# A change to a kernel

A Trainium2 kernel in raw Bass. Each change is traced through the code before it is run; then its result is given, and at the end why.

## The inputs

From the reference program:

~~~python
D_MODEL = 1024
BATCH = 1
SEQ = 1024
DEPTH = 1
HEAD_DIM = 64
N_SB_HEADS = 8
N_FOX_HEADS = 8
D_SB = N_SB_HEADS * HEAD_DIM
D_FOX = N_FOX_HEADS * HEAD_DIM
D_MIX = D_SB + D_FOX
D_IN = 3 * D_SB + 3 * D_FOX + D_MIX + N_FOX_HEADS
Q_BLOCK = 128
EPS = 1e-6
kernel_name = "hybrid_stickbreaking_fox_adaln"
_drawn_inputs = setup_inputs
def setup_inputs(seed: int = 0) -> dict:
    key = jax.random.key(seed)
    ks = jax.random.split(key, 12)
    x = jax.random.normal(ks[0], (BATCH, SEQ, D_MODEL), jnp.float32)
    c = jax.random.normal(ks[1], (BATCH, D_MODEL), jnp.float32)
    w_ada = jax.random.normal(ks[2], (DEPTH, D_MODEL, 3 * D_MODEL), jnp.float32) * (0.1 * D_MODEL ** -0.5)
    b_ada = jax.random.normal(ks[3], (DEPTH, 3 * D_MODEL), jnp.float32) * 0.02
    g_norm = 1.0 + 0.02 * jax.random.normal(ks[4], (DEPTH, D_MODEL), jnp.float32)
    w_in = jax.random.normal(ks[5], (DEPTH, D_MODEL, D_IN), jnp.float32) * (D_MODEL ** -0.5)
    b_f = (jnp.linspace(1.0, 6.0, N_FOX_HEADS, dtype=jnp.float32)[None, :]
           + 0.1 * jax.random.normal(ks[6], (DEPTH, N_FOX_HEADS), jnp.float32))
    g_grp = 1.0 + 0.02 * jax.random.normal(ks[7], (DEPTH, D_MIX), jnp.float32)
    w_out = jax.random.normal(ks[8], (DEPTH, D_MIX, D_MODEL), jnp.float32) * (D_MIX ** -0.5)
    g_final = 1.0 + 0.02 * jax.random.normal(ks[9], (D_MODEL,), jnp.float32)
    return {"x": x, "c": c, "w_ada": w_ada, "b_ada": b_ada, "g_norm": g_norm,
            "w_in": w_in, "b_f": b_f, "g_grp": g_grp, "w_out": w_out, "g_final": g_final}
def setup_inputs(seed=0):
    import zlib
    import numpy as np
    out = dict(_drawn_inputs(seed))
    spreads = {}
    factors = {'g_norm': 3.303, 'g_grp': 5.587, 'g_final': 2.848}
    for name, (base, spread) in spreads.items():
        noise = np.random.default_rng([zlib.crc32(name.encode()), seed]).standard_normal(out[name].shape)
        drawn = base * np.exp(spread * noise) if base else spread * noise
        out[name] = __import__('jax').numpy.asarray(drawn.astype(out[name].dtype))
    for name, factor in factors.items():
        out[name] = (out[name] * factor).astype(out[name].dtype)
    return out
~~~

## The kernel

This version passes the check below. Parts that the changes do not touch are left out, as marked.

~~~python
from contextlib import ExitStack
import numpy as np
import concourse.bass as bass
from concourse import mybir
def hybrid_trunk_kernel(nc, x, x_t, c, w_ada_t, const_cols, w_blocks, w_f, w_out, g_final, identity, out):
    fp32 = mybir.dt.float32
    fp32r = mybir.dt.float32r
    bf16 = mybir.dt.bfloat16
    ALU = mybir.AluOpType
    ACT = mybir.ActivationFunctionType
    P = 128
    SEQ, D = x.shape
    HD = 64
    DC = D // P
    TB = SEQ // P
    HALF = 512
    NHALF = SEQ // HALF
    N_TYPE = 512
    PAIRS = 2 * N_TYPE // P
    STEPS = 2 * TB
    UNITS = PAIRS * STEPS
# ... lines 22 to 44 left out
    N_FIRST = 4
    F_LO = 32
    units = [(p, kind, h) for h in range(NHALF) for p, kind in blocks[:N_FIRST]]
# ... lines 48 to 55 left out
    first_pieces = [(0, 0), (0, 1), (0, 2)]
    for d in range(3, DC):
        first_pieces += [(1, d - 3), (0, d)]
    first_pieces += [(1, d) for d in range(DC - 3, DC)]
    all_units = list(range(UNITS))
    S_PIECE = numbered([(g, j) for g in all_units for j in range(len(pieces(g)))])
    SB_PIECE = numbered([(g, j) for g in all_units if is_sb(g) for j in range(len(pieces(g)))])
    FX_PIECE = numbered([(g, j) for g in all_units if not is_sb(g) for j in range(len(pieces(g)))])
# ... lines 64 to 71 stand in the diff
    for g in all_units + [UNITS]:
        p, i = g // STEPS, g % STEPS
        if g < UNITS and i == V_STEPS[0] and p + 1 < PAIRS:
# ... lines 75 to 81 stand in the diff
    T_ITEM = numbered(t_items)
    T_HI = numbered([e for e in t_items if e[0] != "SS"])
    LO_UNITS = numbered([u for u in units if u[1] != "v"])
    LAST = PAIRS - 1
# ... lines 86 to 103 left out
    x_tiles = x.rearrange("(t p) d -> t p d", p=P)
# ... lines 105 to 108 left out
    with ctx:
        def sb(name, shape, dt=fp32):
            return ctx.enter_context(nc.sbuf_tensor(name, shape, dt))
        def sem(name):
            return ctx.enter_context(nc.semaphore(name))
        y_dram = nc.dram_tensor("y_scratch", (PAIRS, P, SEQ), fp32, kind="Internal").ap()
        y_split_dram = nc.dram_tensor("y_split_scratch", (PAIRS, P, 2, SEQ), fp32, kind="Internal").ap()
        w_split_dram = nc.dram_tensor("w_split_scratch", (NHALF, 2, P, DC, HALF), fp32, kind="Internal").ap()
        c_dram = nc.dram_tensor("forget_scratch", (8, SEQ), fp32, kind="Internal").ap()
# ... lines 118 to 124 stand in the diff
        w_lo = sb("w_lo", [P, 2, DC, P], fp32r)
        def sb_with_early(name, shape, early_shapes):
            base = (nc.sbuf_base + 31) // 32 * 32
            whole = sb(name, shape, fp32r)
            size = 4
            for n in shape[1:]:
                size *= n
            assert nc.sbuf_base == base + size
            early, at = [], base
            for i, early_shape in enumerate(early_shapes):
                early.append(nc.alloc_sbuf_tensor_at(f"{name}_early{i}", early_shape, fp32, offset=at))
# ... lines 136 to 141 stand in the diff
        pt_lo, (roots,) = sb_with_early("pt_lo", [P, TB, 2 * P], [[P, 2, HALF]])
        work = sb("work", [P, 9, SEQ])
        U = [work[:, 0, :], work[:, 1, :]]
        R = [work[:, 2, :], work[:, 3, :]]
        CUM = [work[:, 4, :], work[:, 5, :]]
# ... lines 147 to 152 stand in the diff
        ident = sb("ident", [P, P])
        ident_bf = sb("ident_bf", [P, P], bf16)
        mask_f = sb("mask_f", [P, 2, P])
        mask_bf = sb("mask_bf", [P, 2, P], bf16)
        ones_square = sb("ones", [P, P])
        ones = ones_square[:, 0:1]
        small = sb("small", [P, 192])
# ... lines 160 to 165 left out
        ss_x = small[:, 72:80]
        rms_v = small[:, 80:96]
# ... lines 168 to 170 left out
        ss_o = small[:, 144:160]
# ... lines 172 to 178 left out
        psum = ctx.enter_context(nc.psum_tensor("psum", [P, 8, 512], fp32))
        PROJ = [psum[:, i, :] for i in range(8)]
        SCORE = [psum[:, 2, :], psum[:, 3, :], psum[:, 4, :]]
        TRANS = [psum[:, 5, :], psum[:, 6, :]]
# ... lines 183 to 190 stand in the diff
        s_xscaled = sem("s_xscaled")
        s_wa = [sem(f"s_wa{i}") for i in range(9)]
# ... lines 193 to 202 left out
        s_hlo = sem("s_hlo")
# ... lines 204 to 214 left out
        s_plo = sem("s_plo")
# ... lines 216 to 227 left out
        s_t = sem("s_t")
        s_thi = sem("s_thi")
        s_tfree = sem("s_tfree")
        s_pv = sem("s_pv")
# ... lines 232 to 237 stand in the diff
        s_ylo = sem("s_ylo")
        s_grow = sem("s_grow")
# ... lines 240 to 248 left out
        s_ypl = [sem(f"s_ypl{i}") for i in range(PAIRS - 2)]
# ... lines 250 to 265 left out
        s_xr = [sem(f"s_xr{i}") for i in range(TB)]
        s_store = [sem(f"s_store{i}") for i in range(TB)]
# ... lines 268 to 274 stand in the diff
        def x_room(th, d):
            return x_late[:, d:d + 2, :] if th else work[:, d // 2, :].rearrange("p (a n) -> p a n", a=2)
        def raw_of(b):
            return (w_raw[:], w_early[:, 0], w_early[:, 1], w_f_raw[:])[b] if b < N_FIRST else w_raw[:]
# ... lines 279 to 300 left out
        SQUARES = U[0]
# ... lines 302 to 318 left out
        def _(sp):
# ... lines 320 to 332 left out
            def load_x(th, j):
                sp.dma_start(x_room(th, 2 * j),
                             x_t[th, 2 * j:2 * j + 2].rearrange("c p n -> p c n")).then_inc(s_x[4 * th + j], 16)
            for j in range(4):
                load_x(0, j)
            for n in range(2):
# ... lines 339 to 349 stand in the diff
                load_ada(n)
# ... lines 351 to 393 left out
            def load_x_again(n):
                if n == 0:
                    sp.wait_ge(s_ylo, Y_SPLIT[LAST - 1])
                    for slot in range(2):
# ... lines 398 to 404 stand in the diff
                    sp.wait_ge(s_zst[n - 5], 16)
                sp.dma_start(Z[n], x_tiles[sb_tiles[n]]).then_inc(s_xr[n], 16)
# ... lines 407 to 410 left out
            for g in range(UNITS):
# ... lines 412 to 447 left out
                if i == (3 if p else FORGET_AT + 2) and p % 2 == 0:
                    if p >= 2:
                        sp.wait_ge(s_logit, FX_PIECE[p * STEPS - 1, 1])
# ... lines 451 to 455 left out
            sp.wait_ge(s_logit, FX_PIECE[UNITS - 1, 1])
# ... lines 457 to 463 stand in the diff
            load_z(2)
# ... lines 465 to 469 left out
        def _(pool):
            nc.gpsimd.memset(mask_f[:], 0.0).then_inc(s_mask, 1)
            nc.gpsimd.memset(w_parts(N_FIRST - 1)[0].bitcast(fp32), 0.0).then_inc(s_fzero, 1)
# ... lines 473 to 532 left out
            def sb_probs(g):
                n = (g % TB + 1) * P
                pool.wait_ge(s_scan, SB_UNIT[g])
                nc.gpsimd.tensor_tensor(U[g % 2][:, 0:n - 1], U[g % 2][:, 0:n - 1], R[g % 2][:, 1:n],
                                        ALU.mult).then_inc(s_prob, 1)
            def fx_probs(g):
                n = (g % TB + 1) * P
                pool.wait_ge(s_inv, FX_UNIT[g])
                nc.gpsimd.tensor_scalar(U[g % 2][:, 0:n], U[g % 2][:, 0:n], row_inv[:, g % 2:g % 2 + 1], 1.0,
                                        ALU.mult, ALU.mult).then_inc(s_prob, 1)
            def gate_pair(p):
# ... lines 544 to 552 stand in the diff
            for g in range(UNITS):
                p, i = g // STEPS, g % STEPS
                if g + 1 < UNITS and not is_sb(g + 1):
                    fx_probs(g + 1)
                if g + 2 < UNITS and is_sb(g + 2):
# ... lines 558 to 565 stand in the diff
                before = (p, i - 1)
# ... lines 567 to 570 left out
                if (p, i) == (LAST - 1, STEPS - 2):
                    pool.wait_ge(s_score, S_PIECE[LAST * STEPS - 1, 1])
# ... lines 573 to 576 left out
                if p == LAST:
# ... lines 578 to 592 left out
                    if i == 12:
                        pool.wait_ge(s_score, S_PIECE[LAST * STEPS + TB - 1, 1])
                        load_y_parts(5)
            pool.wait_ge(s_pvd, GROUPS)
            pool.wait_ge(s_t, T_ITEM["T", UNITS - 1, 1])
            nc.gpsimd.tensor_tensor(SQUARES, O_T, O_T, ALU.mult).then_inc(s_sq, 1)
        @block.scalar
        def _(act):
            act.dma_start(ident[:], identity).then_inc(s_id, 16)
# ... lines 602 to 604 left out
            act.wait_ge(s_c, 16)
# ... lines 606 to 619 stand in the diff
            def roots_down(h):
                act.wait_ge(s_rdown, h + 1)
                nc.scalar.activation(roots[:, h, :], psum[:, ROOT_BANK[h], :], ACT.Copy).then_inc(s_rall, 1)
# ... lines 623 to 632 left out
            def h_piece(n):
                th, d = first_pieces[n]
# ... lines 635 to 637 left out
            def proj_out(u, first=True, second=True):
                p, kind, th = units[u]
# ... lines 640 to 654 left out
                if kind == "q":
                    nc.scalar.activation(stacks[0:HD, st, 0, 0, cols], bank[0:HD, :], ACT.Copy, scale=SCALE)
# ... lines 657 to 664 stand in the diff
                        act.wait_ge(s_wlo, len(blocks))
# ... lines 666 to 672 left out
            def scores_out(g):
                for j, (a, e) in enumerate(pieces(g)):
                    if is_sb(g):
# ... lines 676 to 678 left out
                        if j == 0 and g >= 2:
                            act.wait_ge(s_t, T_ITEM["T", g - 2, len(tgroups(g - 2)) - 1])
# ... lines 681 to 684 left out
                if not is_sb(g):
                    n = (g % TB + 1) * P
                    act.wait_ge(s_max, FX_UNIT[g])
                    nc.scalar.activation(U[g % 2][:, 0:n], U[g % 2][:, 0:n], ACT.Exp, bias=neg_max[:, g % 2:g % 2 + 1],
                                         accum_out=row_sum[:, g % 2:g % 2 + 1]).then_inc(s_exp, 1)
            def values_out(q):
                a = (q // (TB // 2)) % 2
                act.wait_ge(s_pv, q + 1)
                if q >= 2:
# ... lines 694 to 699 stand in the diff
                if (p, j) == (1, 0):
                    act.wait_ge(s_ada, 3 * DC)
                bank = TRANS[(n - 1) % 2].rearrange("p (b d) -> p b d", d=P)
                for a in range(2):
                    last = nc.scalar.activation(v_stack[:, p % 2, a, 4 * j:4 * j + 4, 0:HD],
                                                bank[:, :, a * HD:(a + 1) * HD], ACT.Copy)
                last.then_inc(s_thi, 1)
            def pt_out(g):
                for j, (a, e) in enumerate(tgroups(g)):
                    n = T_ITEM["T", g, j]
                    act.wait_ge(s_t, n)
# ... lines 711 to 718 left out
            def last_squares():
                assert D == 2 ** (2 * (D.bit_length() // 2))
                t = TB - 1
                for half, done, sums in ((0, s_finh, ss_x[:, t:t + 1]), (1, s_fin, ss_last)):
                    act.wait_ge(done, 1 if half == 0 else TB)
                    place = (t % 2) * D + half * HALF
                    nc.scalar.activation(pt_hi[:].rearrange("p a n -> p (a n)")[:, place:place + HALF],
                                         RES[t][:, half * HALF:(half + 1) * HALF], ACT.Square, scale=D ** -0.5,
                                         accum_out=sums).then_inc(s_fsq, 1)
# ... lines 728 to 730 left out
            def final_square(t):
                act.wait_ge(s_fin, t + 1)
                nc.scalar.activation(pt_hi[:].rearrange("p a n -> p (a n)")[:, (t % 2) * D:(t % 2 + 1) * D], RES[t],
                                     ACT.Square, accum_out=ss_x[:, t:t + 1]).then_inc(s_fsq, 1)
                act.wait_ge(s_rv, 5 + t)
# ... lines 736 to 752 stand in the diff
                proj_out(u)
            def forget_sums():
                act.wait_ge(s_plo, LO_UNITS[-1, "f", 1])
# ... lines 756 to 758 left out
                act.wait_ge(s_fa, 2)
# ... lines 760 to 778 stand in the diff
                if g == FORGET_AT:
                    forget_sums()
                scores_first = g + 2 < UNITS and is_sb(g + 2)
                if scores_first:
                    scores_out(g + 2)
                if i % 2 == 1 and u < len(units):
# ... lines 785 to 791 left out
            nc.scalar.activation(rms_s[:, TB:2 * TB], rms_v[:, TB:2 * TB], ACT.Sqrt).then_inc(s_rs, 1)
# ... lines 793 to 803 left out
        def _(dve):
            refined = [0]
            def inverse_root(y, v, s, t, number):
# ... lines 807 to 810 left out
                nc.vector.tensor_tensor(t, y, y, ALU.mult).then_inc(s_rn, 1)
                dve.wait_ge(s_rn, steps + 2)
                nc.vector.tensor_tensor(t, t, v, ALU.mult).then_inc(s_rn, 1)
                dve.wait_ge(s_rn, steps + 3)
                nc.vector.tensor_scalar(t, t, -0.5, 1.5, ALU.mult, ALU.add).then_inc(s_rn, 1)
                dve.wait_ge(s_rn, steps + 4)
                nc.vector.tensor_tensor(y, y, t, ALU.mult).then_inc(s_rn, 1)
                dve.wait_ge(s_rn, steps + 5)
                refined[0] += 5
# ... lines 820 to 832 stand in the diff
            nc.vector.memset(ss_o, 0.0).then_inc(s_ones, 1)
            dve.wait_ge(s_id, 16)
            nc.vector.tensor_copy(ident_bf[:], ident[:]).then_inc(s_maskb, 1)
# ... lines 836 to 838 left out
            nc.vector.tensor_tensor(CUM[0], CUM[0], CUM[1], ALU.mult).then_inc(s_cact, 1)
            dve.wait_ge(s_cact, 1)
            def ada_column(n):
# ... lines 842 to 844 left out
                nc.vector.tensor_tensor_reduce(out=stage, in0=stage, in1=CUM[0], scale=1.0, scalar=0.0,
                                               op0=ALU.mult, op1=ALU.add,
                                               accum_out=ada[:, col:col + 1]).then_inc(s_ada, 1)
            def norm_columns(d):
                dve.wait_ge(s_ada, 2 * d + 2)
                nc.vector.tensor_tensor(ada[:, d:d + 1], ada[:, d:d + 1], b_ada_sb[:, d:d + 1], ALU.add)
                nc.vector.scalar_tensor_tensor(out=a_cols[:, d:d + 1], in0=ada[:, DC + d:DC + d + 1],
                                               scalar=b_ada_sb[:, DC + d:DC + d + 1], in1=g_norm_sb[:, d:d + 1],
                                               op0=ALU.add, op1=ALU.mult).then_inc(s_acol, 1)
            dve.wait_ge(s_const, 16)
            nc.vector.tensor_scalar(b_ada_sb[:, DC:2 * DC], b_ada_sb[:, DC:2 * DC], 1.0, None,
                                    ALU.add).then_inc(s_b1, 1)
            dve.wait_ge(s_b1, 1)
            def scale_x(n):
                th, d = first_pieces[n]
                dve.wait_ge(s_rall, th + 1)
                dve.wait_ge(s_acol, d + 1)
                if n >= 2:
                    dve.wait_ge(s_hlo, n - 1)
                nc.vector.scalar_tensor_tensor(out=spare[:, n % 2, :], in0=x_tile(th, d), scalar=a_cols[:, d:d + 1],
                                               in1=roots[:, th, :], op0=ALU.mult, op1=ALU.mult).then_inc(s_xscaled, 1)
            def h_lo_piece(n):
                th, d = first_pieces[n]
                dve.wait_ge(s_hhi, n + 1)
                cols = slice(th * HALF, (th + 1) * HALF)
                nc.vector.scalar_tensor_tensor(out=h_lo[:, d, cols], in0=spare[:, n % 2, :], scalar=ada[:, d:d + 1],
                                               in1=h_hi[:, d, cols].bitcast(fp32), op0=ALU.add,
                                               op1=ALU.subtract).then_inc(s_hlo, 1)
            def proj_out(u, first=True, second=True):
                p, kind, th = units[u]
# ... lines 875 to 879 left out
                if kind == "k":
                    for a in range(2):
                        if a == 0 and first or a == 1 and second:
# ... lines 883 to 886 left out
                            for half in range(2):
                                last = nc.vector.tensor_tensor(
# ... lines 889 to 896 left out
                if kind == "q":
                    for a in range(2):
                        last = nc.vector.scalar_tensor_tensor(
# ... lines 900 to 911 left out
            def scores_out(g):
# ... lines 913 to 926 left out
                for j, (a, e) in enumerate(pieces(g)):
                    dve.wait_ge(s_score, S_PIECE[g, j])
                    nc.vector.tensor_tensor_reduce(
                        out=U[slot][:, a:e], in0=SCORE[(S_PIECE[g, j] - 1) % 3][:, 0:e - a],
                        in1=CUM[unit(g)[1]][:, a:e], scale=1.0, scalar=LOWEST, op0=ALU.add, op1=ALU.max,
                        accum_out=row_max[:, 2 * slot + j:2 * slot + j + 1]).then_inc(s_logit, 1)
# ... lines 933 to 938 left out
            def values_out(q):
                a = (q // (TB // 2)) % 2
# ... lines 941 to 947 stand in the diff
                n = T_ITEM["V", p, j]
                dve.wait_ge(s_thi, T_HI["V", p, j])
                bank = TRANS[(n - 1) % 2].rearrange("p (b d) -> p b d", d=P)
                for a in range(2):
                    last = nc.vector.tensor_tensor(v_stack[:, p % 2, a, 4 * j:4 * j + 4, HD:P],
# ... lines 953 to 955 left out
                last.then_inc(s_tfree, 1)
# ... lines 957 to 963 stand in the diff
                                        ALU.add).then_inc(s_tfree, 1)
            def pt_out(g):
                for j, (a, e) in enumerate(tgroups(g)):
                    n = T_ITEM["T", g, j]
# ... lines 968 to 970 left out
                    nc.vector.tensor_tensor(pt_lo[:, a:e, q0:q0 + P], bank, pt_hi[:, a:e, q0:q0 + P].bitcast(fp32),
                                            ALU.subtract).then_inc(s_tfree, 1)
# ... lines 973 to 980 left out
            def forget_sums():
# ... lines 982 to 984 left out
                nc.vector.tensor_scalar(G_T[0:8, :], G_T[0:8, :], -1.0, bf_neg, ALU.mult, ALU.add).then_inc(s_f, 1)
# ... lines 986 to 989 left out
                nc.vector.tensor_tensor_scan(CUM[0][0:8, :], G_T[0:8, :], CUM[1][0:8, :], 0.0, ALU.add,
                                             ALU.add).then_inc(s_f, 1)
# ... lines 992 to 997 left out
            def columns(d):
# ... lines 999 to 1024 stand in the diff
                p, i = g // STEPS, g % STEPS
                if g + 1 < UNITS and not is_sb(g + 1):
                    inverse_sum(g + 1)
                u = 2 * N_FIRST + 8 * p + i // 2
# ... lines 1029 to 1039 left out
                if p == 0 and i == GATE_FROM + DC:
                    dve.wait_ge(s_ada, 3 * DC)
# ... lines 1042 to 1053 stand in the diff
                    forget_sums()
                if p == LAST and i == 1:
                    dve.wait_ge(s_y, LAST)
                    split_y(LAST - 1, G_T)
                if g + 2 < UNITS:
                    scores_out(g + 2)
                if i % 2 == 1 and u < len(units):
# ... lines 1061 to 1064 left out
            dve.wait_ge(s_pvd, GROUPS)
            dve.wait_ge(s_plo, LO_UNITS[LAST, "g", 1])
# ... lines 1067 to 1100 left out
            def final_norm(t):
# ... lines 1102 to 1104 left out
                for cols in [slice(0, D)] if t < TB - 1 else [slice(0, HALF), slice(HALF, D)]:
                    nc.vector.scalar_tensor_tensor(out=RES[t][:, cols], in0=RES[t][:, cols],
                                                   scalar=row_inv[:, slot:slot + 1], in1=CUM[1][:, cols],
                                                   op0=ALU.mult, op1=ALU.mult).then_inc(s_done, 1)
# ... lines 1109 to 1114 left out
                if t >= 1:
                    final_norm(t - 1)
# ... lines 1117 to 1133 stand in the diff
                cols = slice(th * HALF, (th + 1) * HALF)
                pe.wait_ge(s_hhi, n + 1)
                if (th, d) == (1, 0):
                    pe.wait_ge(s_rall, 2)
                last = None
                for b in range(N_FIRST):
                    u = N_FIRST * th + b
# ... lines 1141 to 1156 left out
            def proj(u, first, last_chunk):
                p, kind, th = units[u]
                b = block_no[p, kind]
                bank = PROJ[proj_bank(u)]
                cols = slice(th * HALF, (th + 1) * HALF)
                if first == 0:
                    pe.wait_ge(s_wlo, b + 1)
                    earlier = [v for v in range(u) if proj_bank(v) == proj_bank(u)]
                    if earlier:
                        before = units[earlier[-1]]
                        if before[1] == "v":
                            pe.wait_ge(s_phi, earlier[-1] + 1)
                        else:
                            pe.wait_ge(s_plo, LO_UNITS[before])
                for c_ in range(first, last_chunk):
                    hi, lo = (w[:, c_, :] for w in w_parts(b))
                    nc.tensor.matmul(bank, hi, h_hi[:, c_, cols], start=(c_ == 0), stop=False)
                    nc.tensor.matmul(bank, hi, h_lo[:, c_, cols], start=False, stop=False)
                    last = nc.tensor.matmul(bank, lo, h_hi[:, c_, cols], start=False, stop=(c_ == DC - 1))
                if last_chunk == DC:
                    last.then_inc(s_proj, 1)
            def scores(g):
# ... lines 1179 to 1186 left out
                for j, (c0, c1) in enumerate(pieces(g)):
# ... lines 1188 to 1197 left out
                    last = nc.tensor.matmul(bank[:, 0:c1 - c0], q, stacks[:, p % 2, a, 2, c0:c1], start=False,
                                            stop=not diagonal)
                    if diagonal:
                        last = nc.tensor.matmul(bank[:, c1 - c0 - P:c1 - c0], ident_bf[:],
                                                mask_bf[:, 0 if is_sb(g) else 1, :], start=False, stop=True)
                    last.then_inc(s_score, 1)
            def next_bank(item):
                n = T_ITEM[item]
                if n > 2:
                    pe.wait_ge(s_tfree, n - 2)
                return TRANS[(n - 1) % 2]
# ... lines 1209 to 1215 stand in the diff
                                               VT[:, (4 * j + k) * P:(4 * j + k + 1) * P], ident[:])
# ... lines 1217 to 1222 stand in the diff
                        last = nc.tensor.transpose(bank[:, (k - a) * P:(k - a + 1) * P],
# ... lines 1224 to 1232 stand in the diff
            def values(q):
                p, a, qb = unit(2 * q)
                g = 2 * q + 1
                pe.wait_ge(s_tfree, T_ITEM["T", g, len(tgroups(g)) - 1])
                if q == 0:
                    pe.wait_ge(s_phi, unit_no[0, "v", 1] + 1)
                if q >= 1:
                    pe.wait_ge(s_pvd, q)
                for k in range(qb + 2):
                    c0 = 0 if k <= qb else P
                    for n, src in enumerate((pt_hi, pt_lo)):
                        last = nc.tensor.matmul(OUT[:, c0:2 * P], v_stack[:, p % 2, a, k, :], src[:, k, c0:2 * P],
                                                start=(k == 0 and n == 0), stop=(k == qb + 1 and n == 1))
                last.then_inc(s_pv, 1)
            def out_products(bank, kind, t, half, pairs):
                for j in pairs:
# ... lines 1249 to 1252 left out
                    for k, (y_, w_) in enumerate(((yh, h_hi), (yh, h_lo), (yl, h_hi))):
                        last = nc.tensor.matmul(psum[:, bank, :], y_, w_[:, m, cols], start=(j == 0 and k == 0),
# ... lines 1255 to 1270 left out
            def fx_part(t, pairs):
# ... lines 1272 to 1281 left out
                if pairs[-1] == PAIRS // 2 - 1 and t == 0:
                    pe.wait_ge(s_ylo, Y_SPLIT[LAST])
                for half in range(2):
                    last = out_products(2 * (t % 4) + half, 1, t, half, pairs)
                    if t == TB - 1 and half == 0:
                        last.then_inc(s_oph, 1)
# ... lines 1288 to 1299 stand in the diff
            scores(0)
            scores(1)
            transpose_v(0, 0)
# ... lines 1303 to 1309 stand in the diff
                        sb_part(n)
                if i == V_STEPS[0] and p + 1 < PAIRS:
# ... lines 1312 to 1314 left out
                if g + 2 < UNITS:
# ... lines 1316 to 1324 stand in the diff
            fx_part(1, range(PAIRS // 2 - 1))
            sum_squares(LAST)
            for t in range(2):
                fx_part(t, [PAIRS // 2 - 1])
            pe.wait_ge(s_tfree, T_ITEM["SS", LAST, 0])
            for t in range(2, TB):
                fx_part(t, range(PAIRS // 2))
def kernel(x, c, w_ada, b_ada, g_norm, w_in, b_f, g_grp, w_out, g_final):
    import concourse.bacc as bacc
    from concourse.bass_utils import run_bass_kernel_spmd
    def columns(v):
        return np.ascontiguousarray(np.asarray(v).reshape(-1, 128).T)
# ... lines 1337 to 1347 left out
    arrays = {
# ... lines 1349 to 1355 left out
        "in_w_out": np.ascontiguousarray(np.asarray(w_out)[0]),
# ... lines 1357 to 1363 stand in the diff
    hybrid_trunk_kernel(nc, *args, out)
    got = run_bass_kernel_spmd(nc, [arrays], core_ids=[0])
    return got.results[0]["out_x"].reshape(batch, seq, d)
~~~

## The check

Each version is built for the chip and then run in the instruction-level simulator with its race detector on. The run must end, and the outputs must be finite and agree with the reference within bounds. A version can fail by a data race, a semaphore race, a deadlock, NaN or inf, wrong values, a read of memory that it has not written, or a refusal by the build. The simulator fills memory that was never written with NaN and refuses most reads of bytes that still belong to an earlier tile.

## Change 1, to the kernel above

~~~diff
--- before.py
+++ after.py
@@ -64,8 +64,9 @@
     SB_UNIT = numbered([g for g in all_units if is_sb(g)])
     FX_UNIT = numbered([g for g in all_units if not is_sb(g)])
     piece_list = list(S_PIECE)
-    def squares_step(p):
-        return 3 if p == PAIRS - 1 else 5
+    SUMS_AT = 4
+    def squares_added(p):
+        return max(0, p - 1)
     FORGET_AT = 9
     V_STEPS = [STEPS - 2, 2]
     t_items = [("V", 0, 0)]
@@ -75,7 +76,9 @@
             t_items.append(("V", p + 1, 0))
         if g < UNITS and i == V_STEPS[1]:
             t_items.append(("V", p, 1))
-        if g == UNITS or p >= 1 and i == squares_step(p):
+        if g < UNITS and (p, i) == (PAIRS - 1, SUMS_AT):
+            t_items += [("SS", p - 2, 0), ("SS", p - 1, 0)]
+        if g == UNITS:
             t_items.append(("SS", p - 1, 0))
         if g < UNITS:
             t_items += [("T", g, j) for j in range(len(tgroups(g)))]
@@ -118,7 +121,6 @@
         sb_dram = nc.dram_tensor("sb_out_scratch", (TB, P, D), fp32, kind="Internal").ap()
         gate_dram = nc.dram_tensor("gate_scratch", (1, D), fp32, kind="Internal").ap()
         h_hi = sb("h_hi", [P, DC, SEQ], fp32r)
-        h_lo = sb("h_lo", [P, DC, SEQ], fp32r)
         w_raw = sb("w_raw", [P, DC, P])
         w_f_raw = sb("w_f_raw", [P, DC, 8])
         w_hi = sb("w_hi", [P, 2, DC, P], fp32r)
@@ -136,6 +138,7 @@
                 at += 4 * int(np.prod(early_shape[1:]))
             assert at <= nc.sbuf_base
             return whole, early
+        h_lo, (_, x_rows) = sb_with_early("h_lo", [P, DC, SEQ], [[P, DC // 2, SEQ], [P, DC // 2, SEQ]])
         stacks, (w_early, ada_early) = sb_with_early("stacks", [P, 2, 2, 3, SEQ], [[P, 2, DC, P], [P, 3, SEQ]])
         v_stack, (x_late,) = sb_with_early("v_stack", [P, 2, 2, TB, P], [[P, DC, HALF]])
         pt_hi, (x_sq, root_diag) = sb_with_early("pt_hi", [P, TB, 2 * P], [[P, 2, HALF], [P, 2, HALF]])
@@ -147,6 +150,7 @@
         VT = work[:, 6, :]
         O_T = work[:, 7, :]
         G_T = work[:, 8, :]
+        sq_sum = sb("sq_sum", [P, 2, SEQ])
         spare = sb("spare", [P, 2, HALF])
         gate_half = spare[:, 0, :]
         o_shift = spare[:, 1, :].rearrange("p (s n) -> p s n", s=2)
@@ -183,8 +187,11 @@
         OUT = psum[:, 7, :]
         s_const = sem("s_const")
         s_x = [sem(f"s_x{i}") for i in range(TB)]
+        s_xrow = [sem(f"s_xrow{i}") for i in range(4)]
         s_xsq = sem("s_xsq")
+        s_xadd = sem("s_xadd")
         s_xsum = sem("s_xsum")
+        s_ssx = sem("s_ssx")
         s_diag = sem("s_diag")
         s_rdown = sem("s_rdown")
         s_rall = sem("s_rall")
@@ -232,6 +239,7 @@
         s_pvs = sem("s_pvs")
         s_pvd = sem("s_pvd")
         s_y = sem("s_y")
+        s_sqa = sem("s_sqa")
         s_sq = sem("s_sq")
         s_yst = sem("s_yst")
         s_yhi = sem("s_yhi")
@@ -268,7 +276,7 @@
         block = ctx.enter_context(nc.Block())
         def proj_bank(u):
             return (2, 3, 4, 5, 0, 1, 7, 6)[u] if u < 2 * N_FIRST else u % 2
-        SUM_BANK = (0, 7)
+        SUM_BANK = 0
         ROOT_BANK = (1, 6)
         def x_tile(th, d):
             return x_late[:, d, :] if th else work[:, d // 2, (d % 2) * HALF:(d % 2 + 1) * HALF]
@@ -339,11 +347,13 @@
                 load_ada(n)
             sp.dma_start(w_early[:, 0], w_block(0, "k")).then_inc(s_wearly[0], 16)
             sp.dma_start(w_early[:, 1], w_block(0, "v")).then_inc(s_wearly[1], 16)
-            for n in range(2, 4):
+            for t in range(4):
+                sp.dma_start(x_rows[:, t, :], x_tiles[4 + t]).then_inc(s_xrow[t], 16)
+            for n in range(2, 6):
                 load_ada(n)
             for j in range(4):
                 load_x(1, j)
-            for n in range(4, 2 * DC):
+            for n in range(6, 2 * DC):
                 load_ada(n)
             load_w(N_FIRST)
             for n in range(2 * DC, 2 * DC + LATE_SLOTS):
@@ -398,7 +408,7 @@
                         sp.wait_ge(s_jst[slot], 16 * len(range(slot, len(jobs), 2)))
                     sp.wait_ge(s_prob, LAST * STEPS)
                 if n == 3:
-                    sp.wait_ge(s_tfree, T_ITEM["SS", LAST - 1, 0])
+                    sp.wait_ge(s_sq, squares_added(LAST - 1))
                 if n == 4:
                     sp.wait_ge(s_logit, FX_PIECE[LAST * STEPS + TB - 1, 1])
                 if n >= 5:
@@ -457,7 +467,7 @@
             sp.dma_start(CUM[1], g_final[0:1, :].partition_broadcast(P)).then_inc(s_row, 16)
             sp.wait_ge(s_t, T_ITEM["T", UNITS - 1, 1])
             load_z(0)
-            sp.wait_ge(s_sq, PAIRS)
+            sp.wait_ge(s_sq, squares_added(LAST))
             sp.wait_ge(s_y, PAIRS)
             load_z(1)
             sp.wait_ge(s_t, T_ITEM["SS", LAST, 0])
@@ -544,9 +554,9 @@
                 pool.wait_ge(s_pvd, (p + 1) * STEPS // 2)
                 pool.wait_ge(s_plo, LO_UNITS[p, "g", 1])
                 nc.gpsimd.tensor_tensor(G_T, G_T, O_T, ALU.mult).then_inc(s_y, 1)
-            def square_pair(p):
-                pool.wait_ge(s_t, T_ITEM["V", p + 1, 1])
-                nc.gpsimd.tensor_tensor(VT, O_T, O_T, ALU.mult).then_inc(s_sq, 1)
+            def add_squares(p):
+                pool.wait_ge(s_sqa, p + 1)
+                nc.gpsimd.tensor_tensor(sq_sum[:, p % 2, :], sq_sum[:, p % 2, :], VT, ALU.add).then_inc(s_sq, 1)
             split_w(N_FIRST)
             sb_probs(0)
             sb_probs(1)
@@ -558,8 +568,8 @@
                     sb_probs(g + 2)
                 if i == 0 and p >= 1:
                     gate_pair(p - 1)
-                if i == 1 and p >= 1:
-                    square_pair(p - 1)
+                if i == 3 and p >= 3:
+                    add_squares(p - 1)
                 b = N_FIRST + 4 * p + i // 4 + 1
                 if i % 4 == 0 and b < len(blocks):
                     split_w(b)
@@ -606,14 +616,17 @@
             nc.scalar.activation(CUM[1], CUM[0], ACT.Sigmoid).then_inc(s_csig, 1)
             act.wait_ge(s_ones, 1)
             nc.scalar.activation(root_first, ones, ACT.Sqrt)
-            def x_squares(th):
+            def x_squares():
                 for d in range(DC):
-                    n = th * DC + d
                     if d % 2 == 0:
-                        act.wait_ge(s_x[n // 2], 16)
-                    if n >= 2:
-                        act.wait_ge(s_xsum, n - 1)
-                    nc.scalar.activation(x_sq[:, n % 2, :], x_tile(th, d), ACT.Square).then_inc(s_xsq, 1)
+                        act.wait_ge(s_x[d // 2], 16)
+                    if d >= 2:
+                        act.wait_ge(s_xadd, max(1, d - 2))
+                    nc.scalar.activation(x_sq[:, d % 2, :], x_tile(0, d), ACT.Square).then_inc(s_xsq, 1)
+            def row_squares(t):
+                act.wait_ge(s_xrow[t], 16)
+                nc.scalar.activation(x_rows[:, t, :], x_rows[:, t, :], ACT.Square,
+                                     accum_out=ss_x[:, 4 + t:5 + t]).then_inc(s_ssx, 1)
             def x_roots(h):
                 act.wait_ge(s_rv, h + 1)
                 nc.scalar.activation(rms_s[:, 4 * h:4 * h + 4], rms_v[:, 4 * h:4 * h + 4], ACT.Sqrt).then_inc(s_rs, 1)
@@ -657,8 +670,8 @@
                     nc.scalar.activation(stacks[0:HD, st, 1, 0, cols], bank[HD:P, :], ACT.Copy,
                                          scale=SCALE).then_inc(s_phi, 1)
                 elif kind == "v":
-                    if p >= 2:
-                        act.wait_ge(s_tfree, T_ITEM["SS", p - 2, 0])
+                    if p >= 4:
+                        act.wait_ge(s_sq, squares_added(p - 2))
                     nc.scalar.activation(VT[:, cols], bank, ACT.Copy).then_inc(s_phi, 1)
                 elif kind == "g":
                     if p == LAST:
@@ -694,6 +707,9 @@
                     act.wait_ge(s_pvd, q - 1)
                 nc.scalar.activation(o_shift[a * HD:(a + 1) * HD, q % 2, :], OUT[HD:P, 0:2 * P],
                                      ACT.Copy).then_inc(s_pvs, 1)
+            def square_pair(p):
+                act.wait_ge(s_pvd, (p + 1) * STEPS // 2)
+                nc.scalar.activation(VT if p >= 2 else sq_sum[:, p, :], O_T, ACT.Square).then_inc(s_sqa, 1)
             def vt_out(p, j):
                 n = T_ITEM["V", p, j]
                 act.wait_ge(s_t, n)
@@ -736,17 +752,21 @@
                 nc.scalar.activation(row_sum[:, t % 2:t % 2 + 1], row_max[:, t % 2:t % 2 + 1],
                                      ACT.Sqrt).then_inc(s_rs, 1)
             split_first_w(0)
-            x_squares(0)
+            x_squares()
             split_first_w(1)
             x_roots(0)
             split_first_w(2)
+            row_squares(0)
+            row_squares(1)
             roots_down(0)
             split_first_w(3)
             for n in range(2 * DC):
-                if first_pieces[n] == (0, 2):
-                    x_squares(1)
+                if n == 1:
+                    row_squares(2)
+                    row_squares(3)
+                if n == 2:
+                    x_roots(1)
                 if first_pieces[n] == (1, 0):
-                    x_roots(1)
                     roots_down(1)
                 h_piece(n)
             for u in range(N_FIRST):
@@ -760,19 +780,21 @@
                 nc.scalar.activation(CUM[1][0:8, :], CUM[1][0:8, :], ACT.Ln, bias=1.0).then_inc(s_fa, 1)
             scores_out(0)
             scores_out(1)
-            for u in range(N_FIRST, 2 * N_FIRST):
+            for u in (4, 7, 5, 6):
                 proj_out(u)
             vt_out(0, 0)
             for g in range(UNITS):
                 p, i = g // STEPS, g % STEPS
                 u = 2 * N_FIRST + 8 * p + i // 2
-                if p == LAST and i == squares_step(p) + 1:
+                if p == LAST and i == SUMS_AT + 1:
                     act.wait_ge(s_rv, 3)
                     nc.scalar.activation(rms_s[:, 0:TB], rms_v[:, 0:TB], ACT.Sqrt).then_inc(s_rs, 1)
                 if i == V_STEPS[0] and p + 1 < PAIRS:
                     vt_out(p + 1, 0)
                 if i == V_STEPS[1]:
                     vt_out(p, 1)
+                    if p >= 1:
+                        square_pair(p - 1)
                 if g % 2 == 0 and g >= 2:
                     values_out(g // 2 - 1)
                 pt_out(g)
@@ -820,13 +842,17 @@
             def mean_square(v, ss, n):
                 nc.vector.tensor_scalar(v, ss, 1.0 / n, EPS, ALU.mult, ALU.add).then_inc(s_rv, 1)
             def x_roots(h):
-                dve.wait_ge(s_xsum, DC * (h + 1))
-                mean_square(rms_v[:, 4 * h:4 * h + 4], psum[:, SUM_BANK[h], 0:4], D)
+                if h == 0:
+                    dve.wait_ge(s_xsum, 1)
+                    mean_square(rms_v[:, 0:4], psum[:, SUM_BANK, 0:4], D)
+                else:
+                    dve.wait_ge(s_ssx, 4)
+                    mean_square(rms_v[:, 4:8], ss_x[:, 4:8], D)
                 dve.wait_ge(s_rv, h + 1)
                 inverse_root(rms_y[:, 4 * h:4 * h + 4], rms_v[:, 4 * h:4 * h + 4], rms_s[:, 4 * h:4 * h + 4],
                              rms_t[:, 4 * h:4 * h + 4], h + 1)
                 for t in range(4):
-                    last = nc.vector.tensor_scalar(root_diag[:, h, t * P:(t + 1) * P], ident[:],
+                    last = nc.vector.tensor_scalar(root_diag[:, 1 - h, t * P:(t + 1) * P], ident[:],
                                                    rms_y[:, 4 * h + t:4 * h + t + 1], None, ALU.mult)
                 last.then_inc(s_diag, 1)
             nc.vector.memset(ones_square[:], 1.0).then_inc(s_ones, 1)
@@ -941,7 +967,8 @@
                 qb = (2 * q) % TB
                 dve.wait_ge(s_pvs, q + 1)
                 if q % (STEPS // 2) == 0 and q > 0:
-                    dve.wait_ge(s_sq, q // (STEPS // 2))
+                    dve.wait_ge(s_sqa, q // (STEPS // 2))
+                    dve.wait_ge(s_y, q // (STEPS // 2))
                 nc.vector.tensor_tensor(O_T[a * HD:(a + 1) * HD, qb * P:(qb + 2) * P], OUT[0:HD, 0:2 * P],
                                         o_shift[a * HD:(a + 1) * HD, q % 2, :], ALU.add).then_inc(s_pvd, 1)
             def vt_out(p, j):
@@ -957,7 +984,7 @@
             def squares_out(p):
                 n = T_ITEM["SS", p, 0]
                 dve.wait_ge(s_t, n)
-                if p >= 2:
+                if p == LAST:
                     dve.wait_ge(s_tfree, T_ITEM["SS", p - 2, 0])
                 cols = slice((p % 2) * TB, (p % 2 + 1) * TB)
                 nc.vector.tensor_tensor(ss_o[:, cols], TRANS[(n - 1) % 2][:, 0:TB], ss_o[:, cols],
@@ -999,26 +1026,29 @@
                 ada_column(2 * d)
                 ada_column(2 * d + 1)
                 norm_columns(d)
+            for d in range(1, DC):
+                dve.wait_ge(s_xsq, d + 1)
+                if d >= 2:
+                    dve.wait_ge(s_xadd, d - 1)
+                nc.vector.tensor_tensor(root_diag[:, 0, :], x_sq[:, 0, :] if d == 1 else root_diag[:, 0, :],
+                                        x_sq[:, d % 2, :], ALU.add).then_inc(s_xadd, 1)
+            columns(0)
             x_roots(0)
-            columns(0)
+            columns(1)
             scale_x(0)
-            columns(1)
-            h_lo_piece(0)
-            scale_x(1)
-            columns(2)
-            h_lo_piece(1)
-            for n in range(2, 2 * DC):
-                if first_pieces[n] == (1, 0):
+            for n in range(2 * DC):
+                if n + 1 < 2 * DC:
+                    scale_x(n + 1)
+                h_lo_piece(n)
+                if n == 0:
                     x_roots(1)
-                scale_x(n)
-                if first_pieces[n][0] == 0 and first_pieces[n][1] + 1 < DC:
-                    columns(first_pieces[n][1] + 1)
-                h_lo_piece(n)
+                if n + 2 < 2 * DC and first_pieces[n + 2][0] == 0:
+                    columns(first_pieces[n + 2][1])
             for u in (0, 1, 3):
                 proj_out(u)
             scores_out(0)
             scores_out(1)
-            for u in (4, 5, 7):
+            for u in (4, 7, 5):
                 proj_out(u)
             vt_out(0, 0)
             for g in range(UNITS):
@@ -1042,12 +1072,12 @@
                     nc.vector.scalar_tensor_tensor(out=a_cols[:], in0=ada[:, 2 * DC:3 * DC], scalar=1.0,
                                                    in1=b_ada_sb[:, 2 * DC:3 * DC], op0=ALU.add,
                                                    op1=ALU.add).then_inc(s_gate, 1)
-                if p >= 1 and i == squares_step(p):
+                if p == LAST and i == SUMS_AT:
+                    squares_out(p - 2)
                     squares_out(p - 1)
-                    if p == LAST:
-                        dve.wait_ge(s_tfree, T_ITEM["SS", LAST - 1, 0])
-                        mean_square(rms_v[:, 0:TB], ss_o[:, 0:TB], N_TYPE)
-                if p == LAST and i == squares_step(p) + 1:
+                    dve.wait_ge(s_tfree, T_ITEM["SS", LAST - 1, 0])
+                    mean_square(rms_v[:, 0:TB], ss_o[:, 0:TB], N_TYPE)
+                if p == LAST and i == SUMS_AT + 1:
                     inverse_root(rms_y[:, 0:TB], rms_v[:, 0:TB], rms_s[:, 0:TB], rms_t[:, 0:TB], 3)
                 pt_out(g)
                 if g == FORGET_AT:
@@ -1117,17 +1147,15 @@
         @block.tensor
         def _(pe):
             pe.wait_ge(s_id, 16)
-            def sum_x_squares(th):
-                for d in range(DC):
-                    pe.wait_ge(s_xsq, th * DC + d + 1)
-                    for t in range(4):
-                        last = nc.tensor.matmul(psum[:, SUM_BANK[th], t:t + 1],
-                                                x_sq[:, d % 2, t * P:(t + 1) * P], ones,
-                                                start=(d == 0 and t == 0), stop=(d == DC - 1 and t == 3))
-                    last.then_inc(s_xsum, 1)
+            def sum_x_squares():
+                pe.wait_ge(s_xadd, DC - 1)
+                for t in range(4):
+                    last = nc.tensor.matmul(psum[:, SUM_BANK, t:t + 1], root_diag[:, 0, t * P:(t + 1) * P], ones,
+                                            start=True, stop=True)
+                last.then_inc(s_xsum, 1)
             def spread_roots(th):
                 pe.wait_ge(s_diag, th + 1)
-                nc.tensor.matmul(psum[:, ROOT_BANK[th], :], ones_square[:], root_diag[:, th, :], start=True,
+                nc.tensor.matmul(psum[:, ROOT_BANK[th], :], ones_square[:], root_diag[:, 1 - th, :], start=True,
                                  stop=True).then_inc(s_rdown, 1)
             def first_piece(n):
                 th, d = first_pieces[n]
@@ -1209,7 +1237,7 @@
             def transpose_v(p, j):
                 pe.wait_ge(s_phi, unit_no[p, "v", j] + 1)
                 if (p, j) == (0, 0):
-                    pe.wait_ge(s_plo, LO_UNITS[-1, "f", 1])
+                    pe.wait_ge(s_plo, LO_UNITS[-1, "f", 0])
                 bank = next_bank(("V", p, j))
                 for k in range(4):
                     last = nc.tensor.transpose(bank[:, k * P:(k + 1) * P],
@@ -1217,6 +1245,8 @@
                 last.then_inc(s_t, 1)
             def transpose_probs(g):
                 pe.wait_ge(s_prob, g + 1)
+                if g == 0:
+                    pe.wait_ge(s_plo, LO_UNITS[-1, "f", 1])
                 for j, (a, e) in enumerate(tgroups(g)):
                     bank = next_bank(("T", g, j))
                     for k in range(a, e):
@@ -1224,9 +1254,9 @@
                                                    U[g % 2][:, k * P:(k + 1) * P], ident[:])
                     last.then_inc(s_t, 1)
             def sum_squares(p):
-                pe.wait_ge(s_sq, p + 1)
+                pe.wait_ge(s_sq, squares_added(p))
                 bank = next_bank(("SS", p, 0))
-                squares = SQUARES if p == LAST else VT
+                squares = SQUARES if p == LAST else sq_sum[:, p % 2, :]
                 for t in range(TB):
                     last = nc.tensor.matmul(bank[:, t:t + 1], squares[:, t * P:(t + 1) * P], ones, start=True, stop=True)
                 last.then_inc(s_t, 1)
@@ -1288,12 +1318,10 @@
                 if pairs[-1] == PAIRS // 2 - 1:
                     last.then_inc(s_op, 1)
             pe.wait_ge(s_ones, 1)
-            sum_x_squares(0)
+            sum_x_squares()
             spread_roots(0)
             for n in range(2 * DC):
-                if first_pieces[n] == (0, 2):
-                    sum_x_squares(1)
-                if first_pieces[n] == (1, 0):
+                if n == 2:
                     spread_roots(1)
                 first_piece(n)
             pe.wait_ge(s_maskb, 2)
@@ -1303,7 +1331,7 @@
             for g in range(UNITS):
                 p, i = g // STEPS, g % STEPS
                 u = 2 * N_FIRST + 8 * p + i // 2
-                if u < len(units) and (p + 1 < PAIRS or i < 4):
+                if 0 < g and u < len(units) and (p + 1 < PAIRS or i < 4):
                     proj(u, (i % 2) * DC // 2, (i % 2 + 1) * DC // 2)
                 if p == LAST:
                     for n in SB_AT.get(i, ()):
@@ -1316,9 +1344,12 @@
                     scores(g + 2)
                 if g % 2 == 0 and g >= 2:
                     values(g // 2 - 1)
-                if p >= 1 and i == squares_step(p):
+                if (p, i) == (LAST, SUMS_AT):
+                    sum_squares(p - 2)
                     sum_squares(p - 1)
                 transpose_probs(g)
+                if g == 0:
+                    proj(u, 0, DC // 2)
             fx_part(0, range(PAIRS // 2 - 1))
             values(GROUPS - 1)
             pe.wait_ge(s_logit, FX_PIECE[UNITS - 1, 1])
@@ -1357,7 +1388,7 @@
         "in_g_final": np.ascontiguousarray(np.asarray(g_final).reshape(1, -1)),
         "in_identity": np.eye(128, dtype=np.float32),
     }
-    nc = bacc.Bacc("TRN2", target_bir_lowering=False, num_devices=1)
+    nc = bacc.Bacc("TRN2", target_bir_lowering=False, num_devices=1, dynamic_dma_scratch_size=4096)
     args = [nc.dram_tensor(n, a.shape, mybir.dt.from_np(a.dtype), kind="ExternalInput").ap()
             for n, a in arrays.items()]
     out = nc.dram_tensor("out_x", (seq, d), mybir.dt.float32, kind="ExternalOutput").ap()
~~~

### Trace

1. Hunks in order (PAIRS=8, STEPS=16, LAST=7, DC=8, TB=8).
- `squares_step` replaced by `SUMS_AT=4`, `squares_added(p)=max(0,p-1)`.
- `t_items`: only SS 5, SS 6 at (7,4) and SS 7 at the end.
- `h_lo` moves to `sb_with_early`; alias `x_rows` covers chunks 4..7.
- New `sq_sum` [P,2,SEQ], 8 KiB per partition.
- New semaphores `s_xrow[0..3]`, `s_xadd`, `s_ssx`, `s_sqa`; `SUM_BANK=0`.
- SP: loads `x_rows`, reorders `load_ada`, two waits move to `s_sq`.
- Pool: `add_squares` at i==3, p>=3.
- ACT: `x_squares` for half 0 only, `row_squares`, "v" wait, `square_pair`, new order.
- DVE: adds into `root_diag[:,0]`, slot `1-h`, `values_out` waits, new order.
- PE: sum, spread, waits on "f", `proj` moved at g==0.
- DMA scratch set to 4096.

2. `s_sq` counts. `add_squares(p-1)` runs for p=3..7, so pairs 2..6 give 1..5; the final `SQUARES` op gives 6. `squares_added`: pair 2→1, 5→4, 6→5, 7→6. These agree. `sum_squares(5)` waits 4 and reads `sq_sum[:,1]` (pairs 1,3,5). `sum_squares(6)` waits 5 and reads slot 0 (pairs 0,2,4,6). Pair 7 comes from `SQUARES` into `ss_o` columns 8..15, after `s_tfree` for SS 5. Sums match the old ones.

3. `add_squares` against its neighbours on Pool. Does `add_squares(4)` read `sq_sum[:,0]` unordered with `add_squares(2)`? Its wait `s_sqa>=5` comes from ACT `square_pair(4)`, which follows ACT's "v" copy of pair 5 with `act.wait_ge(s_sq, squares_added(3))`=2. Ordered. `add_squares(2)` waits `s_sqa>=3`, covering the ACT writes of slots 0 and 1.

4. `VT` reuse. `square_pair(p-1)` writes `VT` at (p,2) after `vt_out(p,1)`, whose `act.wait_ge(s_t, n)` follows PE's last read of `VT` for pair p. The next writer is the "v" copy of pair p+1, which waits `squares_added(p-1)`: for p+1=4 that is 1, the add of pair 2. For pairs 2 and 3 no square is in `VT`, since `square_pair(0)` and `(1)` write `sq_sum`; `square_pair(2)` runs at (3,2), after pair 3's V is transposed. Deadlock? The "v" unit index is u=8+8p+i//2; its step is in left-out lines, but Pool's add at i==3 needs only the ACT op at i==2. `load_x_again(3)` waits 5, the last read of `VT`. The final `load_z(1)` waits 6. Both close.

5. `O_T`. `square_pair(p)` waits `s_pvd>=8(p+1)`. DVE `values_out(8k)` overwrites after `s_sqa>=k` and `s_y>=k`. For k=1: DVE reaches q=8 at about g=18, and ACT's `square_pair(0)` sits at g=18 ahead of `values_out(8)`, needing `s_pvd>=8` from q=7. No cycle. k runs to 7; `s_sqa` reaches 7. The `s_y` wait replaces the order the old Pool queue gave.

6. `x_sq` slots. ACT d=2 waits `s_xadd>=1`: add d=1 read both slots. d=3 waits 1: slot 1 read by add 1, fine. d=4 writes slot 0, read by add d=2, count 2; wait `max(1,2)`=2. d=7 waits 5; add d=5 is count 5. DVE adds chain on `s_xadd>=d-1`. PE waits 7. Four `start=True` matmuls into separate columns of bank 0 do not accumulate, so clearing bits is harmless.

7. `root_diag` slots. `x_roots(0)` writes slot 1, first write. `x_roots(1)` writes slot 0, which PE read in `sum_x_squares`; DVE waited `s_xsum>=1` earlier. `spread_roots(th)` reads `1-th`, matching. Bank 0 is later `proj_bank(4)`, first written at piece (1,0), n=3, behind `s_rall>=2`, after DVE's read. Bank 6 is written by `spread_roots(1)` at n==2 and read by `roots_down(1)` before the same wait.

8. Start-up cycle. ACT: `x_roots(1)` at n==2 waits `s_rv>=2`. DVE runs `x_roots(1)` after `h_lo_piece(0)`, needing `s_hhi>=1` and `s_ssx>=4`. ACT issues `row_squares(2,3)` at n==1 before `h_piece(1)`, after `h_piece(0)`. Good. DVE then waits for the root from ACT; ACT needs `h_piece(1)`, fed by `scale_x(1)`, already issued. PE `spread_roots(1)` follows `first_piece(1)`, which may need `h_lo_piece(1)`; DVE reaches it after `scale_x(2)`=(0,2), needing only `s_rall>=1`. `scale_x(3)`=(1,0) needs `s_rall>=2`: ACT `roots_down(1)` at n=3, PE spread after piece 1. `h_lo_piece(1)` is issued before `scale_x(3)`. No cycle.

9. `scale_x(n+1)` ahead of `h_lo_piece(n)`: it waits `s_hlo>=n`, given by `h_lo_piece(n-1)`, issued earlier. Slots differ. `columns`: pieces are (0,0),(0,1),(0,2),(1,0),(0,3),(1,1),(0,4)... n=0 gives `columns(2)` before `scale_x(2)` at n=1; n=2 gives `columns(3)` before `scale_x(4)` at n=3; order 0..7 is kept for `s_acol`.

10. `x_rows` alias. The DMA writes and `row_squares` touch `h_lo` chunks 4..7. The first `h_lo` write there is (0,4), n=6, after DVE's `s_ssx>=4`. Every chunk is rewritten under `h_lo` before PE reads. `x_rows` is an fp32 tensor, so the DMA does not cast. `x_tiles[4+t]` holds tokens 512.., one per partition, matching `rms_v[:,4+t]`.

11. `ss_x[:,4:8]` as `accum_out`. `ss_x` is not cleared in the printed lines. `row_sum` and `final_square` use `accum_out` repeatedly without a memset, and correct softmax sums over repeated slots require overwrite. `final_square` and `last_squares` rewrite columns 4..7 long after DVE's read, behind `s_fin` and `s_finh`.

12. `mean_square` for h=1 increments `s_rv` to 2, as before; `s_rs` order is 1, 2, 3. `x_roots(1)` writes fresh columns.

13. Reorder (4,7,5,6). `s_phi` and `s_plo` waits use unit numbers: `LO_UNITS` numbers the units in list order, giving non-"v" units 0,1,3,4,5,7 the counts 1..6, with `LO_UNITS[-1,"f",1]`=6 and `[-1,"f",0]`=3. Units 4,5,6,7 are q,k,v,f of half 1 in banks 0,1,7,6. With DVE order 4,7,5, count 5 now means unit 7 done and count 6 means unit 5 done. A wait for 6 still covers both. A wait for 5, meant for (0,"k",1), is now met by unit 7. Who waits for it? `proj(9)` uses bank 1, `earlier[-1]`=5, kind k: `pe.wait_ge(s_plo, LO_UNITS[before])`=5. But `proj(9)` starts at g=2, after `transpose_probs(0)` with its new wait for 6. Covered. `proj(8)` in bank 0 waits 4, correct. `scores(0)`, `scores(1)` precede; their waits are left out, and DVE's `scores_out(0,1)` come before units 4.., so they use half 0. Later scores needing half 1 of k follow g=0.

14. `transpose_v(0,0)` is item 1, bank 5 = unit 3's bank; waits count 3. Correct. Item 2 is ("T",0,0), bank 6, unit 7's; waits 6. `s_phi`: 6 means unit 7, 7 means unit 5, 8 unit 6. `values(0)` waits `unit_no[0,"v",1]+1`=7, guarding bank 7 against ACT's read for unit 6, which is now count 8. `transpose_v(0,1)` also waits 7 and reads `VT[:,512:]`, written by unit 6. Is 8 implied? `values(0)` waits `s_tfree` for T of g=1; DVE `pt_out` follows `s_thi` from ACT `pt_out`, issued after `proj_out(6)`. `transpose_v(0,1)` at i==2 is item 4: `next_bank` waits `s_tfree>=2`, DVE's `pt_out(0)`, after ACT's `pt_out(0)`. ACT's queue is FIFO, but issue order is not completion; the chain rests on a later ACT increment, which counts in order on `s_thi` after the copy on the same engine. No ACT wait on `s_phi` is shown.

15. Space: growth 8 KiB, scratch shrinks 12 KiB. Pool DMAs with a 4 KiB ring lie in left-out lines.

16. Weighing. Counts and cycles close. The riskiest access is PE's read of `VT[:,512:]` and write of bank 7 under the shifted `s_phi` count, closed by waits on `s_tfree` through later ACT instructions. A pass is forecast, with a data race the main risk.

Verdict before the run: it passes the check (chance of passing: 62 in 100).

### Result

The version failed with a data race.

~~~text
RaceCondition: Single-core race (core 0)
READ(v_stack_early0_53) without proper synchronization with prior op WRITE(v_stack_early0_53) that updates s_x4 to 16, but this READ only waited on s_x4 >= 0. The prior op is SDMA packets on HWDGE queue of SP (qSPDynamicHW) engines 0,1,2,3,4,5,6,7,8,9,10,11,12,13,14,15 (#17 on engine 0).
Prior Instruction I-77 :  SP DMACopy out=[dt.float32@v_stack_early0_53_set:[[4096, 128], [512, 2], [1, 512]]] in=[dt.float32@in_x_t_set+524288:[[512, 128], [65536, 2], [1, 512]]] queue=qSPDynamicHW mode=Copy oob_is_err=True cce_op=AluOpType.bypass single_packet=False ant_dge_precooked=True  update:S[s_x4]+=16
Current Instruction I-2703 : DVE TensorScalarPtr wait:S[s_hlo]>=2 out=[dt.float32@spare_set+512:[[1024, 128], [1, 512]]] in=[dt.float32@v_stack_early0_53_set:[[4096, 128], [1, 512]], dt.float32@small_set+176:[[192, 128], [1, 1]], dt.float32@pt_lo_early0_56_set+512:[[1024, 128], [1, 512]]] op0=AluOpType.mult reverse0=False op1=AluOpType.mult reverse1=False apply_transpose=False is_tensor_scalar_addr=False is_scalar_tensor_tensor=True is_tensor_tensor_scan=False negate_second_output=False  update:S[s_xscaled]++1
~~~

## Trying a fix

The message names a DVE read of `v_stack_early0`, which is `x_late`, against the SP load that raises `s_x4` to 16. The read's own wait is `s_hlo` >= 2 and it writes slot 1 of `spare`, so it is `scale_x(3)`, piece (1, 0), with column 0 of `a_cols`. Before the change ACT's `x_squares(1)` waited for `s_x[4]` to `s_x[7]`, and its chain through `s_xsum` and the roots reached DVE. The change drops it; the half 1 roots now come from `x_rows` under `s_xrow`. No printed wait on the last four `s_x` semaphores remains. `load_x(1, j)` fills chunks `2j` and `2j + 1`, so pieces (1, 2), (1, 4) and (1, 6) have no printed wait on their own `s_x` either. DVE can wait for each pair before its first reader, `scale_x`, the only remaining reader of half 1 through `x_tile`.

~~~diff
--- before.py
+++ after.py
@@ -885,4 +885,6 @@
                 th, d = first_pieces[n]
                 dve.wait_ge(s_rall, th + 1)
+                if th == 1 and d % 2 == 0:
+                    dve.wait_ge(s_x[4 + d // 2], 16)
                 dve.wait_ge(s_acol, d + 1)
                 if n >= 2:
~~~

Each even chunk of half 1 now waits for its load's full 16, and DVE's program order carries the wait to the odd chunk. `s_xscaled` passes the order on to ACT, which later overwrites `v_stack`. SP issues `load_x(1, 0)` after `load_ada(5)`; DVE has run `columns(0)` to `columns(2)` before `scale_x(3)`, so no cycle is likely. The main risk is a hidden race from the order (4, 7, 5, 6), where `s_phi` >= 7 no longer means unit 6. Chance of passing: 77 in 100.

The patched version passed the check.

The run confirms that the wait in `scale_x` closes the reported race, and nothing further was reported; the patched version was not run on a chip. It cures the fault and adds no order beyond what the reads need: each wait names the semaphore of the load that fills that pair of chunks. The change stays whole. "The only remaining reader" and the order passed on by `s_xscaled` rest partly on left-out lines of `h_piece`.

## Why change 1 failed

The rule comes from the Trainium skill, page "DMA: Bandwidth & Descriptors": the ordering a kernel author has is the completion semaphore, and once the full 16 has arrived, the data has landed.

Before the change, `x_roots(1)` on DVE waited `s_xsum>=16` ahead of the first half-1 `scale_x`, which protected every later read of `x_late`. Now `s_rall>=2` rests on the half-0 loads and on `x_rows`, and says nothing about `x_late`.

On a chip (not run), DVE could read `x_late` before the load lands and form wrong `h_hi` and `h_lo`. Timing may often hide this.

The trace in hindsight. No step visited the waits removed with `x_squares(1)`. Step 1 wrote "`x_squares` for half 0 only" and did not list the semaphores that lost their waiter. It also said of SP that "two waits move to `s_sq`": only the one for `n == 3` moves there, while the one before `load_z(1)` was already on `s_sq` and changes only its count. Step 8 wrote "`scale_x(3)`=(1,0) needs `s_rall>=2`" and tested that only for a cycle, not for what `s_rall` still covers. Step 9 checked `spare` and `s_acol` but not `in0=x_tile(th, d)`.

The printed code showed the gap: `load_x` increments `s_x[4 * th + j]`, the new wait `s_x[d // 2]` reaches only 0..3, and `scale_x` had no `s_x` wait.

Step 16 therefore ranked the wrong access as riskiest. Step 14's shifted `s_phi` count assumes that `unit_no` follows list order, which is not printed. The patched version keeps the order (4, 7, 5, 6) and the check accepted it, which settles nothing about the chip.

To carry over. When a change removes or reroutes the step that first waited on a DMA's semaphore, list every semaphore that loses its waiter. Then check that each remaining reader of that buffer still has a chain back to that DMA's own count of 16.
